# A change to a kernel

A Trainium2 kernel in raw Bass for eight cores. Each change is traced through the code before it is run; then its result is given, and at the end why.

## The inputs

From the reference program:

~~~python
D_MODEL = 1024
BATCH = 8
SEQ = 4096
DEPTH = 1
DA_HEADS = 4
DA_HEAD_DIM = 64
DA_V_DIM = 2 * DA_HEAD_DIM
DA_WIDTH = DA_HEADS * DA_V_DIM
QK_WIDTH = DA_HEADS * 2 * DA_HEAD_DIM
FT_GROUPS = 4
FT_GROUP_DIM = 128
FT_WIDTH = FT_GROUPS * FT_GROUP_DIM
MIX_WIDTH = DA_WIDTH + FT_WIDTH
IN_PROJ_WIDTH = 2 * QK_WIDTH + DA_WIDTH + FT_WIDTH
D_FF = 2816
CONV_WIDTH = 3
Q_BLOCK = 128
EPS = 1e-6
SUBLN_EPS = 1e-5
def setup_inputs(seed: int = 0) -> dict:
    key = jax.random.key(seed)
    ks = jax.random.split(key, 16)
    f32 = jnp.float32
    nrm = lambda k, shape, s: (jax.random.normal(k, shape, f32) * s)
    return {
        "x": jax.random.normal(ks[0], (BATCH, SEQ, D_MODEL), f32),
        "g_mix": 1.0 + nrm(ks[1], (DEPTH, D_MODEL), 0.02),
        "w_in": nrm(ks[2], (DEPTH, D_MODEL, IN_PROJ_WIDTH), D_MODEL ** -0.5),
        "lambda_q1": nrm(ks[3], (DEPTH, DA_HEAD_DIM), 0.1),
        "lambda_k1": nrm(ks[4], (DEPTH, DA_HEAD_DIM), 0.1),
        "lambda_q2": nrm(ks[5], (DEPTH, DA_HEAD_DIM), 0.1),
        "lambda_k2": nrm(ks[6], (DEPTH, DA_HEAD_DIM), 0.1),
        "g_subln": 1.0 + nrm(ks[7], (DEPTH, DA_V_DIM), 0.02),
        "w_ft": nrm(ks[8], (DEPTH, FT_GROUPS, FT_GROUP_DIM, FT_GROUP_DIM), FT_GROUP_DIM ** -0.5),
        "w_out": nrm(ks[9], (DEPTH, MIX_WIDTH, D_MODEL), MIX_WIDTH ** -0.5),
        "g_ffn": 1.0 + nrm(ks[10], (DEPTH, D_MODEL), 0.02),
        "w_up": nrm(ks[11], (DEPTH, D_MODEL, 2 * D_FF), D_MODEL ** -0.5),
        "w_conv": nrm(ks[12], (DEPTH, CONV_WIDTH, 2 * D_FF), CONV_WIDTH ** -0.5),
        "b_conv": nrm(ks[13], (DEPTH, 2 * D_FF), 0.01),
        "w_down": nrm(ks[14], (DEPTH, D_FF, D_MODEL), D_FF ** -0.5),
        "g_final": 1.0 + nrm(ks[15], (D_MODEL,), 0.02),
    }
~~~

## The kernel

This version passes the check below. Parts that the changes do not touch are left out, as marked.

~~~python
import math
from contextlib import ExitStack
import numpy as np
import concourse.bass as bass
import concourse.mybir as mybir
from concourse.bass_utils import run_bass_kernel_spmd
F32 = mybir.dt.float32
BF16 = mybir.dt.bfloat16
F16 = mybir.dt.float16
I32 = mybir.dt.int32
AF = mybir.ActivationFunctionType
ALU = mybir.AluOpType
AX = mybir.AxisListType
S_LEN = 4096
D = 1024
NT = S_LEN // 128
KC = D // 128
NH = 4
DFF = 2816
NCH = DFF // 128
EPS = 1e-6
SUBLN_EPS = 1e-5
LAMBDA_INIT = 0.8 - 0.6 * math.exp(0.0)
SLOPES = [2.0 ** (-8.0 * (h + 1) / NH) for h in range(NH)]
PI_IN = 3.1415925
FT_NORM = 1.0 / math.sqrt(4096.0 * 128.0)
def build_program():
    nc = bass.Bass("TRN2", target_bir_lowering=False, dynamic_dma_scratch_size=8192)
    def dr(n, shp, dt=F32, kind="ExternalInput"):
        return nc.dram_tensor(n, shp, dt, kind=kind).ap()
# ... lines 31 to 44 left out
    wup_s = nc.dram_tensor("wup_s", [NCH, 128, 2 * KC * 128], BF16).ap()
    wdn_s = nc.dram_tensor("wdn_s", [DFF, D], BF16).ap()
    wout_s = nc.dram_tensor("wout_s", [D, D], BF16).ap()
    y_s = nc.dram_tensor("y_s", [64, 128, 512], BF16).ap()
    SB0 = (nc.sbuf_base + 31) // 32 * 32
    MIX_O, CON_O, QT_O, KT_O, R_O = 0, 65536, 67584, 100352, 133120
    def at(name, shape, dt, off):
        return nc.alloc_sbuf_tensor_at(name, shape, dt, offset=SB0 + off)
    with ExitStack() as st:
        def sem(name):
            return st.enter_context(nc.semaphore(name))
# ... lines 56 to 61 left out
        ssF = at("ssF", [128, 8], F32, CON_O + 1536)
        ssE = at("ssE", [128, 4], F32, CON_O + 1568)
        ssq = at("ssqA", [128, 4], F32, CON_O + 1600)
        rden = at("rden", [128, 8], F32, CON_O + 1632)
        ssb = at("ssb", [128, 4], F32, CON_O + 1664)
        R2f = at("R2f", [128, 4], F32, CON_O + 1696)
        fpm = at("fpm", [128, NH, 2, 4], F32, CON_O + 1728)
        T2 = at("T2", [128, 64], BF16, CON_O + 1856)
        R2 = at("R2", [128, 4], I32, CON_O + 1984)
        win_sb = mixT[:, 0:4, :].rearrange("p a (b n) -> p (a b) n", n=2048)
        QT = at("QT", [128, NH, S_LEN], BF16, QT_O)
        KT = at("KT", [128, NH, S_LEN], BF16, KT_O)
        VA = at("VA", [128, NT, NH, 129], BF16, R_O)
        colb = at("colb", [128, NH, 60], F32, R_O + 33024)
        Bt = at("Bt", [128, NH, 2, 256], F16, R_O + 33984)
        ident16 = at("ident16", [128, 128], F16, R_O + 38080)
        G = at("G", [128, 4, 256], BF16, R_O + 38336)
        Qp = at("Qp", [128, 2, 2, 512], BF16, R_O + 73152)
        X_O, H_O, E_O = R_O + 40384, R_O + 56768, R_O + 77248
        NX = 3
# ... lines 82 to 101 left out
        WC = at("WC", [128, 256], F32, QT_O + 2 * 8192 + 7168)
# ... lines 103 to 105 left out
        PH = [at("PH%d" % i, [128, 8, 128], I32, X_O + 4096 * i) for i in range(4)]
        MB = at("MB", [128, 64, 128], BF16, H_O)
        Oul = at("Oul", [128, 3, 3, 387], F32, X_O)
        Zb = [at("Zb0", [128, 512], BF16, X_O + 13952), at("Zb1", [128, 512], BF16, E_O + 8192)]
# ... lines 110 to 112 left out
        Y2 = [at("Y2_%d" % i, [128, 8, 512], BF16, KT_O + 8192 * i) for i in range(3)]
# ... lines 114 to 124 left out
        pt = st.enter_context(nc.psum_tensor("pt", [128, 1024], BF16))
        pa = st.enter_context(nc.psum_tensor("pa", [128, 1024], F32))
        pb = st.enter_context(nc.psum_tensor("pb", [128, 1024], F32))
        pc = st.enter_context(nc.psum_tensor("pc", [128, 1536], F32))
        N_CONST = 5 * 16
        SC128 = 2.0 * PI_IN / 128.0
        SC64 = 2.0 * PI_IN / 64.0
        SC4096 = 2.0 * PI_IN / 4096.0
        s_wupc, s_wdnc, s_woutc, s_wcv = sem("w_upcast"), sem("w_dncast"), sem("w_outcast"), sem("w_conv")
        s_wd, s_wo, s_gffn, s_gfin = sem("w_dn"), sem("w_out"), sem("w_gffn"), sem("w_gfin")
        s_proj, s_evA, s_evD, s_vev, s_xnA = sem("a_proj"), sem("a_evA"), sem("a_evD"), sem("a_vev"), sem("a_xn")
        s_phs, s_ph, s_MB, s_G = sem("d_phs"), sem("d_ph"), sem("d_MB"), sem("d_G")
        s_qz, s_qp, s_qk, s_exp = sem("b_qz"), sem("b_qp"), sem("b_qk"), sem("b_exp")
        s_ptf, s_pte = sem("b_ptf"), sem("b_pte")
        s_yst = [sem("d_yst%d" % i) for i in range(2)]
        s_y2 = [sem("d_y2_%d" % i) for i in range(3)]
        def evicted(n):
            sp, oi = divmod(n, 12)
            if on_scalar(oi):
                return s_evA, 4 * sp + oi // 2 + 1
            return s_evD, 8 * sp + (oi // 2 + 1 if oi < 8 else oi - 8 + 5)
        def on_scalar(oi):
            return oi < 8 and oi % 2 == 0
        NSP = NT // 4
        s_iota0, s_iotaB, s_iotaF, s_const, s_lam, s_lame = sem("a_iota"), sem("a_iotaB"), sem("a_iotaF"), sem("a_const"), sem("a_lam"), sem("a_lame")
        s_pre, s_prep, s_sin, s_wfs, s_gm2 = sem("a_pre"), sem("a_prep"), sem("a_sin"), sem("a_wfs"), sem("a_gm2")
        def phases(e, c):
            if c == 0:
                e.wait_ge(s_xnA, NT)
            if c >= 4:
                e.wait_ge(s_MB, c - 3)
            for i in range(8):
                e.scalar_tensor_tensor(out=PH[c % 4][:, i, :], in0=kp[:], scalar=row[:, 8 * c + i:8 * c + i + 1], in1=offt[:], op0=ALU.mult, op1=ALU.add).then_inc(s_phs, 1)
            e.wait_ge(s_phs, 8 * (c + 1))
            e.tensor_single_scalar(out=PH[c % 4][:], in_=PH[c % 4][:], scalar=4095, op=ALU.bitwise_and).then_inc(s_ph, 1)
        def sines(e, c):
            e.wait_ge(s_ph, c + 1)
            e.activation(out=MB[:, 8 * c:8 * c + 8, :], in_=PH[c % 4][:], func=AF.Sin, scale=SC4096, bias=nbias[:, 0:1]).then_inc(s_MB, 1)
        def projection():
            s_x = [sem("a_x%d" % i) for i in range(NX)]
# ... lines 165 to 170 left out
                def load_x(t):
                    if t >= NX:
                        e.wait_ge(s_xnA, t - NX + 1)
                    e.dma_start(out=xt[t % NX][:], in_=x_d[t * 128:(t + 1) * 128, :]).then_inc(s_x[t % NX], 16)
# ... lines 175 to 185 left out
            def a_pool(e):
# ... lines 187 to 210 left out
                for n in range(2):
                    e.wait_ge(*evicted(12 * n))
                    for c in range(2):
                        rows = slice(c * 64, c * 64 + 64)
                        e.tensor_copy(out=Qp[rows, n, c, :], in_=QT[rows, 0, n * 512:(n + 1) * 512]).then_inc(s_qp, 1)
                e.wait_ge(s_xnA, NT)
                e.dma_start(out=wout_s[:, :], in_=wout_d[:, :]).then_inc(s_woutc, 16)
                for c in range(2):
                    e.dma_start(out=wdn_s[c * (DFF // 2):(c + 1) * (DFF // 2), :], in_=wdn_d[c * (DFF // 2):(c + 1) * (DFF // 2), :]).then_inc(s_wdnc, 16)
            def a_tensor(e):
                e.wait_ge(s_ident, 1)
                for sp in range(NSP + 1):
                    for tt in range(4):
                        t = sp * 4 + tt
                        if sp < NSP:
# ... lines 226 to 228 left out
                            for kc in range(KC):
                                ins = e.transpose(pt[:, kc * 128:(kc + 1) * 128], xn[t % 2][:, kc * 128:(kc + 1) * 128], ident[:])
                            ins.then_inc(s_tr, 1)
                        if sp > 0:
                            hs = (sp - 1) % 2
                            for oi in range(tt * 3, tt * 3 + 3):
# ... lines 235 to 243 left out
                                for kc in range(KC):
                                    ins = e.matmul(pc[:, bank * 512:(bank + 1) * 512], lhsT=win_sb[:, kc, col0:col0 + 128], rhs=hT[hs][:, kc, :], start=(kc == 0), stop=(kc == KC - 1))
                                ins.then_inc(s_proj, 1)
                        if t == 28:
                            e.wait_ge(s_sin, 2)
                            e.wait_ge(s_wfs, 32)
                            for g in range(4):
                                pg = pa if g < 2 else pb
                                for ri in range(2):
                                    c0 = 512 + g % 2 * 256 + ri * 128
                                    ins = e.matmul(pg[:, c0:c0 + 128], lhsT=WC[:, ri * 128:(ri + 1) * 128], rhs=wfs[g // 2][:, g % 2, :], start=True, stop=True)
                            ins.then_inc(s_gm2, 1)
                        if sp < NSP:
                            pv = pa if t % 2 == 0 else pb
# ... lines 258 to 262 left out
                            for kc in range(KC):
                                ins = e.matmul(pv[:, 0:512], lhsT=hT[sp % 2][:, kc, tt * 128:(tt + 1) * 128], rhs=win_sb[:, kc, 1024:1536], start=(kc == 0), stop=(kc == KC - 1))
                            ins.then_inc(s_v, 1)
            def a_scalar(e):
                def statistics(t):
                    c = t % 4
                    e.wait_ge(s_x[t % NX], 16 * (t // NX + 1))
                    if t >= 4:
                        e.wait_ge(s_xnA, t - 3)
                    if t >= 2:
                        e.wait_ge(s_tr, t - 1)
                    e.activation(out=xn[t % 2][:], in_=xt[t % NX][:], func=AF.Square, accum_out=ssq[:, c:c + 1]).then_inc(s_sq, 1)
                    e.wait_ge(s_var, t + 1)
                    e.activation(out=ssq[:, c:c + 1], in_=ssq[:, c:c + 1], func=AF.Ln).then_inc(s_ln, 1)
                    e.wait_ge(s_ln, t + 1)
                    e.activation(out=ssq[:, c:c + 1], in_=ssq[:, c:c + 1], func=AF.Exp, scale=-0.5).then_inc(s_rstd, 1)
                statistics(0)
                for sp in range(NSP + 1):
                    for tt in range(4):
# ... lines 282 to 284 left out
                        if t == 20:
                            e.wait_ge(s_lam, 4)
                            e.activation(out=lams[:, 2:4], in_=lams[:, 0:2], func=AF.Exp).then_inc(s_lame, 1)
                        if t == 26:
                            e.wait_ge(s_prep, 18)
                            for half in range(2):
                                e.activation(out=WC[:, half * 128:(half + 1) * 128], in_=ci2[:, half, :], func=AF.Sin, scale=SC128, bias=nbias[:, 0:1]).then_inc(s_sin, 1)
                            e.activation(out=T2[:], in_=t2_i[:], func=AF.Sin, scale=SC64, bias=nbias[:, 0:1]).then_inc(s_sin, 1)
                        if t == 21:
                            e.wait_ge(s_pre, 1)
# ... lines 295 to 297 left out
                        if sp < NSP:
                            e.wait_ge(s_tr, t + 1)
                            if tt == 0 and sp >= 2:
                                e.wait_ge(s_proj, 12 * (sp - 1))
                            e.activation(out=hT[sp % 2][:, :, tt * 128:(tt + 1) * 128], in_=pt[:].rearrange("p (k n) -> p k n", k=KC), func=AF.Copy).then_inc(s_hT, 1)
                        if sp > 0:
                            for oi in range(tt * 3, tt * 3 + 3):
                                n = (sp - 1) * 12 + oi
                                if on_scalar(oi):
                                    e.wait_ge(s_proj, n + 1)
                                    dst = (QT, KT)[oi // 4]
                                    e.activation(out=dst[:, oi % 4, (sp - 1) * 512:sp * 512], in_=pc[:, n % 3 * 512:(n % 3 + 1) * 512], func=AF.Copy).then_inc(s_evA, 1)
                                    if sp == NSP:
                                        sines(e, oi // 2)
            def a_vector(e):
                def scaled(t):
                    c = t % 4
                    e.wait_ge(s_sq, t + 1)
                    e.tensor_scalar(out=ssq[:, c:c + 1], in0=ssq[:, c:c + 1], scalar1=1.0 / D, scalar2=EPS, op0=ALU.mult, op1=ALU.add).then_inc(s_var, 1)
                    e.wait_ge(s_rstd, t + 1)
                    if t >= 2:
                        e.wait_ge(s_tr, t - 1)
                    e.scalar_tensor_tensor(out=xn[t % 2][:], in0=xt[t % NX][:], scalar=ssq[:, c:c + 1], in1=gmix[:], op0=ALU.mult, op1=ALU.mult).then_inc(s_xnA, 1)
                def constants(part):
                    if part == 0:
                        e.wait_ge(s_iotaB, 1)
# ... lines 324 to 347 left out
                    elif part == 13:
                        e.wait_ge(s_prep, 4)
                        e.tensor_scalar(out=ci[:], in0=ci[:], scalar1=pcol[:, 0:1], scalar2=None, op0=ALU.mult).then_inc(s_prep, 1)
                        e.tensor_scalar(out=ricol[:], in0=pcol[:], scalar1=64.0, scalar2=None, op0=ALU.is_ge).then_inc(s_prep, 1)
                        e.tensor_copy(out=row[:], in_=row_i[:]).then_inc(s_prep, 1)
                        e.tensor_copy(out=p64[:], in_=p64_i[:]).then_inc(s_prep, 1)
                    elif part == 14:
# ... lines 355 to 357 left out
                        e.tensor_scalar(out=offc[:, 0:1], in0=ricol[:], scalar1=-1024.0, scalar2=3072.0, op0=ALU.mult, op1=ALU.add).then_inc(s_prep, 1)
                        e.tensor_scalar(out=offc[:, 1:2], in0=ricol[:], scalar1=3072.0, scalar2=None, op0=ALU.mult).then_inc(s_prep, 1)
                        e.tensor_scalar(out=offc[:, 2:3], in0=ricol[:], scalar1=-16.0, scalar2=48.0, op0=ALU.mult, op1=ALU.add).then_inc(s_prep, 1)
                    elif part == 15:
# ... lines 362 to 368 left out
                        e.tensor_single_scalar(out=t2_i[:], in_=t2_i[:], scalar=63, op=ALU.bitwise_and).then_inc(s_prep, 1)
                    elif part == 22:
                        e.wait_ge(s_gm2, 1)
                        for i, pg in enumerate((pa, pb)):
                            e.tensor_scalar(out=G[:, 2 * i:2 * i + 2, :].rearrange("p g n -> p (g n)"), in0=pg[:, 512:1024], scalar1=FT_NORM, scalar2=None, op0=ALU.mult).then_inc(s_G, 1)
                    elif part == 16:
                        e.wait_ge(s_lame, 1)
                        e.scalar_tensor_tensor(out=lams[:, 4:5], in0=lams[:, 3:4], scalar=-LAMBDA_INIT, in1=lams[:, 2:3], op0=ALU.add, op1=ALU.subtract)
                e.memset(nbias[:], -PI_IN)
                e.wait_ge(s_iota0, 1)
                e.tensor_single_scalar(out=ident[:], in_=iota_i[:], scalar=0, op=ALU.is_equal).then_inc(s_ident, 1)
                e.wait_ge(s_gm, 16)
                scaled(0)
                for sp in range(NSP + 1):
                    for tt in range(4):
                        t = sp * 4 + tt
                        if t + 1 < NT:
                            scaled(t + 1)
                        constants(4 * sp + tt - 8)
# ... lines 388 to 398 left out
                        if sp < NSP:
                            e.wait_ge(s_v, t + 1)
                            pv = pa if t % 2 == 0 else pb
                            e.tensor_copy(out=VA[:, t, :, 0:128], in_=pv[:, 0:512].rearrange("p (h v) -> p h v", h=NH)).then_inc(s_vev, 1)
                        if t == NT - 1:
                            phases(e, 0)
            return a_sync, a_pool, a_tensor, a_scalar, a_vector
        def attention():
            s_av, s_avb, s_oev = sem("b_av"), sem("b_avb"), sem("b_oev")
            s_num, s_nrm, s_ot, s_ss, s_var, s_ln, s_rstd, s_on = (sem("b_" + n) for n in ("num", "nrm", "ot", "ss", "var", "ln", "rstd", "on"))
            ptf = pt[:].bitcast(F32)
            blocks = [(h, r) for h in range(NH) for r in range(8)]
            steps = [(n, h, r, kt) for n, (h, r) in enumerate(blocks) for kt in range(NT)]
            F0 = 24
            def group_of(n, r, kt):
                return 2 * n + (1 if kt >= 4 * r + 2 else 0)
            def closes(r, kt):
                return kt == 4 * r + 1 or kt == NT - 1
            def slot_places(r):
                opening = 4 * r + 2
                return sorted([0, opening] + [k for k in (7, 11, 15, 19, 23) if abs(k - opening) >= 3][:4])
            def unit_at(n, r, kt):
                places = slot_places(r)
                if n < 1 or kt not in places:
                    return None
                if n < F0:
                    u = 6 * (n - 1) + places.index(kt)
                    return None if u >= 128 else ("z" if u % 2 == 0 else "y", u // 2)
                m = 6 * (n - F0) + places.index(kt)
                return None if m >= 32 else ("f", m)
            TURN = 28
            uses = []
            for n, h, r, kt in steps:
                if unit_at(n, r, kt):
                    uses.append(unit_at(n, r, kt))
                if n >= 1 and kt == TURN:
                    uses.append(("turn", n - 1))
            uses.append(("turn", len(blocks) - 1))
            use_no = {u: i for i, u in enumerate(uses)}
            def combine_places(r):
                return {0: (4, 8, 12, 16), 1: (2, 8, 12, 16), 2: (2, 4, 6, 12)}.get(r, (2, 4, 6, 9))
            def acc_ap(idx):
                o0 = (idx // 3) * 512 + (idx % 3) * 129
                return pc[:, o0:o0 + 129]
            def oul(t, idx):
                return Oul[:, t, idx // 3, (idx % 3) * 129:(idx % 3) * 129 + 129]
            def oul_rows(i0):
                return Oul[:, 0, :, :].rearrange("p b v -> p (b v)")[:, i0 * 129:(i0 + 4) * 129].rearrange("p (j v) -> p j v", j=4)[:, :, 0:128]
            def out_cols(m):
                q, g = divmod(m, 4)
                return mixT[:, 4 + g, :].rearrange("p (kb kq) -> p kb kq", kq=64)[:, :, q * 8:(q + 1) * 8]
            def b_sync(e):
                e.dma_start(out=wcv[:, 0:3, :], in_=wconv_d.rearrange("t (c p) -> p t c", p=128), allow_slow_non_contiguous=True).then_inc(s_wcv, 16)
                e.dma_start(out=wcv[:, 3, :], in_=bconv_d.rearrange("(c p) -> p c", p=128), allow_slow_non_contiguous=True).then_inc(s_wcv, 16)
                for b in range(64):
                    e.wait_ge(s_pte, use_no[("y", b)] + 1)
                    e.dma_start(out=y_s[b, :, :], in_=Yb[b % 2][:]).then_inc(s_yst[b % 2], 16)
                for i in range(2):
                    e.wait_ge(s_yst[i], 16 * 32)
                src = y_s.rearrange("b (r k) c -> r b k c", r=2)
                for q in range(8):
                    if q < 3:
                        e.wait_ge(s_qk, 8 * NT * (q + 1))
                    else:
                        e.wait_ge(s_ptf, use_no[("f", 4 * q - 9)] + 1)
                    for ro in range(2):
                        e.dma_start(out=Y2[q % 3][ro * 64:(ro + 1) * 64, :, :], in_=src[ro, :, q * 8:(q + 1) * 8, :]).then_inc(s_y2[q % 3], 16)
            def b_pool(e):
                for n, (h, r) in enumerate(blocks):
                    if n >= 2:
                        e.wait_ge(s_qk, NT * (n - 1))
                        for c in range(2):
                            rows = slice(c * 64, c * 64 + 64)
                            e.tensor_copy(out=Qp[rows, n % 2, c, :], in_=QT[rows, h, r * 512:(r + 1) * 512]).then_inc(s_qp, 1)
            def turn(e, m):
                e.wait_ge(s_on, 4 * (m + 1))
                e.wait_ge(s_pte, use_no[("turn", m)])
                for j in range(4):
                    ins = e.transpose(pt[:, j * 128:(j + 1) * 128], on_t[:, j, :], ident[:])
                ins.then_inc(s_ptf, 1)
            def turn_last(e):
                turn(e, len(blocks) - 1)
            def b_tensor(e):
                def qk(si):
                    n, h, r, kt = steps[si]
                    a = kt - 4 * r
                    wrong = {0: (0, 128, 0, 128), 1: (0, 256, 0, 0), 2: (256, 512, 1, 0), 3: (384, 512, 1, 0)}.get(a)
                    ps = pa if si % 2 == 0 else pb
                    if kt == 0:
                        e.wait_ge(s_qp, 2 * (n + 1))
                    if si >= 2:
                        e.wait_ge(s_exp, si - 1)
                    for c in range(2):
                        ins = e.matmul(ps[:, c * 512:(c + 1) * 512], lhsT=KT[:, h, kt * 128:(kt + 1) * 128], rhs=Qp[:, n % 2, c, :], start=True, stop=wrong is None)
                    if wrong is not None:
                        lo, hi, side, m0 = wrong
                        for c in range(2):
                            ins = e.matmul(ps[:, c * 512 + lo:c * 512 + hi], lhsT=ident16[:], rhs=Bt[:, h, side, m0:m0 + hi - lo], start=False, stop=True)
                    ins.then_inc(s_qk, 1)
                def av(si):
                    n, h, r, kt = steps[si]
                    g = group_of(n, r, kt)
                    opens = kt == 0 or kt == 4 * r + 2
                    e.wait_ge(s_exp, si + 1)
                    for c in range(2):
                        for j in range(4):
                            idx = c * 4 + j
                            if opens and idx % 3 == 0 and g >= 1:
                                e.wait_ge(s_oev, 3 * (g - 1) + idx // 3 + 1)
                            ins = e.matmul(acc_ap(idx), lhsT=Eb[:, si % 3, c, j * 128:(j + 1) * 128], rhs=VA[:, kt, h, :], start=(opens and idx % 3 == 0), stop=(closes(r, kt) and idx in (2, 5, 7)))
                            if closes(r, kt) and idx in (2, 5):
                                ins.then_inc(s_avb, 1)
                    ins.then_inc(s_av, 1)
                def unit(kind, i):
                    e.wait_ge(s_pte, use_no[(kind, i)])
                    if kind == "z":
                        for g in range(4):
                            for ri in range(2):
                                ins = e.matmul(ptf[ri * 64:(ri + 1) * 64, g * 128:(g + 1) * 128], lhsT=mixT[:, 4 + g, i:S_LEN:64], rhs=G[:, g, ri * 128:(ri + 1) * 128], start=(g == 0), stop=(g == 3))
                    elif kind == "y":
                        ins = e.matmul(ptf, lhsT=MB[:, i, :], rhs=Zb[i % 2][:], start=True, stop=True)
                    else:
                        q, g = divmod(i, 4)
                        e.wait_ge(s_y2[q % 3], 32 * (q // 3 + 1))
                        for k in range(8):
                            ins = e.matmul(ptf[:, k * 64:(k + 1) * 64], lhsT=Y2[q % 3][:, k, g * 128:(g + 1) * 128], rhs=T2[:], start=(k == 0), stop=(k == 7))
                    ins.then_inc(s_ptf, 1)
                e.wait_ge(s_evA, 4 * NSP)
                e.wait_ge(s_evD, 8 * NSP)
                e.wait_ge(s_vev, NT)
                e.wait_ge(s_qz, 2)
                e.wait_ge(s_G, 2)
                qk(0)
                qk(1)
                e.wait_ge(s_MB, 8)
                for si, (n, h, r, kt) in enumerate(steps):
                    if si + 2 < len(steps):
                        qk(si + 2)
                    if unit_at(n, r, kt):
                        unit(*unit_at(n, r, kt))
                    av(si)
                    if kt == TURN and n >= 1:
                        turn(e, n - 1)
            def b_scalar(e):
                def rstd(m):
                    e.wait_ge(s_var, m + 1)
                    e.activation(out=ssb[:], in_=ssb[:], func=AF.Ln).then_inc(s_ln, 1)
                    e.wait_ge(s_ln, m + 1)
                    e.activation(out=ssb[:], in_=ssb[:], func=AF.Exp, scale=-0.5).then_inc(s_rstd, 1)
                e.wait_ge(s_proj, 12 * NSP)
                for c in range(4, 8):
                    sines(e, c)
                for si, (n, h, r, kt) in enumerate(steps):
                    a = kt - 4 * r
                    ps = pa if si % 2 == 0 else pb
                    e.wait_ge(s_qk, si + 1)
                    if si >= 3:
                        e.wait_ge(s_av, si - 2)
                    e.activation(out=Eb[:, si % 3, :, :].rearrange("p c n -> p (c n)"), in_=ps[:, 0:1024], func=AF.Exp, bias=colb[:, h, a + 28:a + 29], scale=0.125).then_inc(s_exp, 1)
                    if kt == 22 and n >= 1:
                        rstd(n - 1)
                rstd(len(blocks) - 1)
            def combine_part(e, m, part):
                h, r = blocks[m]
                if part == 0:
                    e.wait_ge(s_oev, 6 * (m + 1))
                    for idx in range(8):
                        e.tensor_scalar(out=oul(0, idx), in0=oul(0, idx), scalar1=fpm[:, h, 0, idx % 4:idx % 4 + 1], scalar2=None, op0=ALU.mult).then_inc(s_num, 1)
                elif part == 1:
                    for idx in range(8):
                        e.wait_ge(s_num, 16 * m + idx + 1)
                        e.scalar_tensor_tensor(out=oul(0, idx), in0=oul(1 + m % 2, idx), scalar=fpm[:, h, 1, idx % 4:idx % 4 + 1], in1=oul(0, idx), op0=ALU.mult, op1=ALU.add).then_inc(s_num, 1)
                elif part == 2:
                    e.wait_ge(s_num, 16 * (m + 1))
                    e.reciprocal(out=rden[:], in_=Oul[:, 0, :, :].rearrange("p b v -> p (b v)")[:, 128:1032:129]).then_inc(s_nrm, 1)
                    e.wait_ge(s_nrm, 9 * m + 1)
                    for idx in range(8):
                        e.tensor_scalar(out=oul(0, idx)[:, 0:128], in0=oul(0, idx)[:, 0:128], scalar1=rden[:, idx:idx + 1], scalar2=None, op0=ALU.mult).then_inc(s_nrm, 1)
                else:
                    e.wait_ge(s_nrm, 9 * (m + 1))
                    e.scalar_tensor_tensor(out=oul_rows(0), in0=oul_rows(4), scalar=lams[:, 4:5], in1=oul_rows(0), op0=ALU.mult, op1=ALU.add).then_inc(s_ot, 1)
                    e.wait_ge(s_ot, m + 1)
                    for j in range(4):
                        o_j = oul(0, j)[:, 0:128]
                        e.scalar_tensor_tensor(out=oul(0, 4 + j)[:, 0:128], in0=o_j, scalar=1.0, in1=o_j, op0=ALU.mult, op1=ALU.mult, accum_out=ssb[:, j:j + 1]).then_inc(s_ss, 1)
                    e.wait_ge(s_ss, 4 * (m + 1))
                    e.tensor_scalar(out=ssb[:], in0=ssb[:], scalar1=1.0 / 128, scalar2=SUBLN_EPS, op0=ALU.mult, op1=ALU.add).then_inc(s_var, 1)
            def combine(e, m):
                for part in range(4):
                    combine_part(e, m, part)
            def scaled_rows(e, m):
                e.wait_ge(s_rstd, m + 1)
                if m >= 1:
                    e.wait_ge(s_ptf, use_no[("turn", m - 1)] + 1)
                for j in range(4):
                    e.scalar_tensor_tensor(out=on_t[:, j, :], in0=oul(0, j)[:, 0:128], scalar=ssb[:, j:j + 1], in1=gsub[:], op0=ALU.mult, op1=ALU.mult).then_inc(s_on, 1)
            def rows_out(e, m):
                h, r = blocks[m]
                e.wait_ge(s_ptf, use_no[("turn", m)] + 1)
                e.tensor_copy(out=mixT[:, h, r * 512:(r + 1) * 512], in_=pt[:, 0:512]).then_inc(s_pte, 1)
            def b_vector(e):
                def unit_out(kind, i):
                    e.wait_ge(s_ptf, use_no[(kind, i)] + 1)
                    if kind == "z":
                        e.tensor_copy(out=Zb[i % 2][:], in_=ptf).then_inc(s_pte, 1)
                    elif kind == "y":
                        if i >= 2:
                            e.wait_ge(s_yst[i % 2], 16 * (i // 2))
                        e.tensor_copy(out=Yb[i % 2][:], in_=ptf).then_inc(s_pte, 1)
                    else:
                        e.tensor_copy(out=out_cols(i), in_=ptf.rearrange("p (k n) -> p n k", k=8)).then_inc(s_pte, 1)
                phases(e, 7)
                e.wait_ge(s_MB, 8)
                for si, (n, h, r, kt) in enumerate(steps):
                    if closes(r, kt):
                        g = group_of(n, r, kt)
                        if kt == NT - 1:
                            t = 0
                            if n >= 1:
                                e.wait_ge(s_on, 4 * n)
                        else:
                            t = 1 + n % 2
                            if n >= 2:
                                e.wait_ge(s_num, 16 * (n - 1))
                        for bk in range(3):
                            w_ = 387 if bk < 2 else 258
                            if bk < 2:
                                e.wait_ge(s_avb, 2 * g + bk + 1)
                            else:
                                e.wait_ge(s_av, si + 1)
                            e.tensor_copy(out=Oul[:, t, bk, 0:w_], in_=pc[:, bk * 512:bk * 512 + w_]).then_inc(s_oev, 1)
                    if unit_at(n, r, kt):
                        unit_out(*unit_at(n, r, kt))
                    if n >= 1:
                        for part, place in enumerate(combine_places(r)):
                            if kt == place:
                                combine_part(e, n - 1, part)
                        if kt == 26:
                            scaled_rows(e, n - 1)
                        if kt == TURN:
                            rows_out(e, n - 1)
            return (b_sync, b_pool, b_tensor, b_scalar, b_vector), (steps, blocks, uses, use_no, turn_last, combine, scaled_rows, rows_out)
        def mlp(steps, blocks, uses, use_no, turn_last, combine, scaled_rows, rows_out):
            NB = 8
            HU = 2 * NCH
# ... lines 644 to 650 left out
            HEAD = 5
            up_buf = (pc, pa, pb)
            def fronts_of(b):
                return list(range(4 * b + HEAD, min(4 * b + HEAD + 4, NT)))
            def banks(q):
                return up_buf[q % 3][:, 0:1024].rearrange("p (h n) -> p h n", h=2)
            def f_sync(e):
                def load_wup(n):
                    if n >= 3:
                        e.wait_ge(s_up, 2 * (n - 2))
                    e.dma_start(out=wup[n % 3][:].rearrange("p a k c -> p (a k c)"), in_=wup_s[n % NCH, :, :]).then_inc(s_wup[n % 3], 16)
                def load_x(T):
                    if T >= NX1:
                        e.wait_ge(s_y[T % NX1], 16 * (T // NX1))
                    e.dma_start(out=x1[:, T % NX1, :], in_=x_d[T * 128:(T + 1) * 128, :]).then_inc(s_x[T % NX1], 16)
                def store_y(g):
                    e.wait_ge(s_yn, g + 1)
                    e.dma_start(out=y_d[g * 128:(g + 1) * 128, :], in_=x1[:, g % NX1, :]).then_inc(s_y[g % NX1], 16)
                e.wait_ge(s_qp, 2 * 16)
                e.wait_ge(s_woutc, 16)
                for c in range(4):
                    e.dma_start(out=Wout[:, 2 * c:2 * c + 2, :], in_=wout_s[c * 256:(c + 1) * 256, :].rearrange("(k p) n -> p k n", p=128)).then_inc(s_wo, 16)
                e.wait_ge(s_qp, 2 * 24)
                e.wait_ge(s_wupc, 16 * 2 * KC)
                load_wup(0)
                load_wup(1)
                e.wait_ge(s_ptf, use_no[("f", 31)] + 1)
                for T in range(HEAD):
                    load_x(T)
                e.wait_ge(s_qk, len(steps))
                e.dma_start(out=gffn[:], in_=gffn_d.partition_broadcast(128)).then_inc(s_gffn, 16)
                e.wait_ge(s_pte, len(uses))
                e.dma_start(out=gfin[:], in_=gfin_d.partition_broadcast(128)).then_inc(s_gfin, 16)
                for b in range(NB):
# ... lines 685 to 699 left out
                for slot in range(NX1):
                    e.wait_ge(s_y[slot], 16 * len(range(slot, NT, NX1)))
            def f_pool(e):
                e.wait_ge(s_wdnc, 32)
                e.wait_ge(s_pte, len(uses))
                for i in range(NCH):
                    e.dma_start(out=Wdn[:, i, :], in_=wdn_s[i * 128:(i + 1) * 128, :]).then_inc(s_wd, 16)
                for u in range(NB * NCH):
                    b, i = divmod(u, NCH)
                    if i == 0 and b >= 1:
                        e.wait_ge(s_down, 8 * b)
                    e.wait_ge(s_silu, u + 1)
                    e.wait_ge(s_cnv, 4 * (u + 1))
                    e.tensor_tensor(out=aT[:, i, :], in0=tgv[u % 3][:, 0, :, :].rearrange("p h n -> p (h n)"), in1=tgv[u % 3][:, 1, :, :].rearrange("p h n -> p (h n)"), op=ALU.mult).then_inc(s_aT, 1)
            def f_tensor(e):
                def out_proj(T):
                    pp = pa if T % 2 == 0 else pb
                    if T >= 2:
                        e.wait_ge(s_x1, T - 1)
                    for half in range(2):
                        for kc in range(KC):
                            ins = e.matmul(pp[:, half * 512:(half + 1) * 512], lhsT=mixT[:, kc, T * 128:(T + 1) * 128], rhs=Wout[:, kc, half * 512:(half + 1) * 512], start=(kc == 0), stop=(kc == KC - 1))
                    ins.then_inc(s_outp, 1)
                def turn(T):
                    e.wait_ge(s_xn, T + 1)
                    if T >= 1:
                        e.wait_ge(s_h2T, T)
                    else:
                        e.wait_ge(s_pte, len(uses))
                    for kc in range(KC):
                        ins = e.transpose(pt[:, kc * 128:(kc + 1) * 128], xn2[T % 2][:, kc * 128:(kc + 1) * 128], ident[:])
                    ins.then_inc(s_tr, 1)
                def up(b, i, gv):
                    q = 2 * i + gv
# ... lines 734 to 738 left out
                    for half in range(2):
                        if i == 0 and gv == 0:
                            e.wait_ge(s_h2T, 4 * b + 3 if half == 0 else min(4 * b + 5, NT))
                        lo, hi = b * 512 + half * 256 - 1, b * 512 + half * 256 + 257
                        o = 0
# ... lines 744 to 749 left out
                def down(g):
                    b, j = divmod(g, 4)
                    if g >= 1:
                        e.wait_ge(s_res, g)
                    for half in range(2):
                        for i in range(NCH):
                            if j == 0 and half == 0:
                                e.wait_ge(s_aT, b * NCH + i + 1)
                            ins = e.matmul(pc[:, half * 512:(half + 1) * 512], lhsT=aT[:, i, j * 128:(j + 1) * 128], rhs=Wdn[:, i, half * 512:(half + 1) * 512], start=(i == 0), stop=(i == NCH - 1))
                        ins.then_inc(s_down, 1)
# ... lines 760 to 794 left out
                def square(T):
                    e.wait_ge(s_x1, T + 1)
                    if T >= 2:
                        e.wait_ge(s_tr, T - 1)
                    c = T % 8
                    e.activation(out=xn2[T % 2][:], in_=x1[:, T % NX1, :], func=AF.Square, accum_out=ssF[:, c:c + 1]).then_inc(s_sq, 1)
                    e.wait_ge(s_var, T + 1)
                    e.activation(out=ssF[:, c:c + 1], in_=ssF[:, c:c + 1], func=AF.Ln).then_inc(s_ln, 1)
                    e.wait_ge(s_ln, T + 1)
                    e.activation(out=ssF[:, c:c + 1], in_=ssF[:, c:c + 1], func=AF.Exp, scale=-0.5).then_inc(s_rstd, 1)
                def transposed(T):
                    e.wait_ge(s_tr, T + 1)
                    e.activation(out=mixT[:, :, T * 128:(T + 1) * 128], in_=pt[:].rearrange("p (k m) -> p k m", k=KC), func=AF.Copy).then_inc(s_h2T, 1)
                def final_rstd(g):
                    j = g % 4
                    e.wait_ge(s_res, g + 1)
                    if g >= 4:
                        e.wait_ge(s_yn, g - 3)
                    e.activation(out=junkF[:], in_=x1[:, g % NX1, :], func=AF.Square, accum_out=ssE[:, j:j + 1]).then_inc(s_sqE, 1)
                    e.wait_ge(s_varE, g + 1)
                    e.activation(out=ssE[:, j:j + 1], in_=ssE[:, j:j + 1], func=AF.Ln).then_inc(s_lnE, 1)
                    e.wait_ge(s_lnE, g + 1)
                    e.activation(out=ssE[:, j:j + 1], in_=ssE[:, j:j + 1], func=AF.Exp, scale=-0.5).then_inc(s_rstdE, 1)
                def silu(u):
                    e.wait_ge(s_cnv, 4 * u + 2)
                    e.activation(out=tgv[u % 3][:, 0, :, :], in_=tgv[u % 3][:, 0, :, :], func=AF.Silu).then_inc(s_silu, 1)
# ... lines 821 to 848 left out
                def residual(T):
                    pp = pa if T % 2 == 0 else pb
                    xs = x1[:, T % NX1, :]
                    e.wait_ge(s_x[T % NX1], 16 * (T // NX1 + 1))
                    e.wait_ge(s_outp, T + 1)
                    e.tensor_tensor(out=xs, in0=xs, in1=pp[:], op=ALU.add).then_inc(s_x1, 1)
                def normed(T):
                    xs = x1[:, T % NX1, :]
                    c = T % 8
                    e.wait_ge(s_sq, T + 1)
                    e.tensor_scalar(out=ssF[:, c:c + 1], in0=ssF[:, c:c + 1], scalar1=1.0 / D, scalar2=EPS, op0=ALU.mult, op1=ALU.add).then_inc(s_var, 1)
                    e.wait_ge(s_rstd, T + 1)
                    e.scalar_tensor_tensor(out=xn2[T % 2][:], in0=xs, scalar=ssF[:, c:c + 1], in1=gffn[:], op0=ALU.mult, op1=ALU.mult).then_inc(s_xn, 1)
# ... lines 862 to 916 left out
        def sync(e):
            a_sync(e)
            b_sync(e)
            f_sync(e)
        def pool(e):
            a_pool(e)
            b_pool(e)
            f_pool(e)
        def tensor(e):
            a_tensor(e)
            b_tensor(e)
            f_tensor(e)
        def scalar(e):
            a_scalar(e)
            b_scalar(e)
            f_scalar(e)
        def vector(e):
            a_vector(e)
            b_vector(e)
            f_vector(e)
# ... lines 937 to 943 left out
def kernel(**inputs):
    nc = build_program()
    x = np.asarray(inputs["x"], dtype=np.float32)
    B = x.shape[0]
# ... lines 948 to 961 left out
~~~

## The check

Each version is built for the chip and then run in the instruction-level simulator with its race detector on. The run must end, and the outputs must be finite and agree with the reference within bounds. A version can fail by a data race, a semaphore race, a deadlock, NaN or inf, wrong values, a read of memory that it has not written, or a refusal by the build. The simulator fills memory that was never written with NaN and refuses most reads of bytes that still belong to an earlier tile.

## Change 1, to the kernel above

~~~diff
--- before.py
+++ after.py
@@ -68,6 +68,7 @@
         fpm = at("fpm", [128, NH, 2, 4], F32, CON_O + 1728)
         T2 = at("T2", [128, 64], BF16, CON_O + 1856)
         R2 = at("R2", [128, 4], I32, CON_O + 1984)
+        mhalf = at("mhalf", [128, 4], F32, CON_O + 2016)
         win_sb = mixT[:, 0:4, :].rearrange("p a (b n) -> p (a b) n", n=2048)
         QT = at("QT", [128, NH, S_LEN], BF16, QT_O)
         KT = at("KT", [128, NH, S_LEN], BF16, KT_O)
@@ -136,6 +137,7 @@
         s_phs, s_ph, s_MB, s_G = sem("d_phs"), sem("d_ph"), sem("d_MB"), sem("d_G")
         s_qz, s_qp, s_qk, s_exp = sem("b_qz"), sem("b_qp"), sem("b_qk"), sem("b_exp")
         s_ptf, s_pte = sem("b_ptf"), sem("b_pte")
+        s_mhalf = sem("w_mhalf")
         s_yst = [sem("d_yst%d" % i) for i in range(2)]
         s_y2 = [sem("d_y2_%d" % i) for i in range(3)]
         def evicted(n):
@@ -375,6 +377,7 @@
                         e.wait_ge(s_lame, 1)
                         e.scalar_tensor_tensor(out=lams[:, 4:5], in0=lams[:, 3:4], scalar=-LAMBDA_INIT, in1=lams[:, 2:3], op0=ALU.add, op1=ALU.subtract)
                 e.memset(nbias[:], -PI_IN)
+                e.memset(mhalf[:], -0.5).then_inc(s_mhalf, 1)
                 e.wait_ge(s_iota0, 1)
                 e.tensor_single_scalar(out=ident[:], in_=iota_i[:], scalar=0, op=ALU.is_equal).then_inc(s_ident, 1)
                 e.wait_ge(s_gm, 16)
@@ -405,38 +408,40 @@
             return a_sync, a_pool, a_tensor, a_scalar, a_vector
         def attention():
             s_av, s_avb, s_oev = sem("b_av"), sem("b_avb"), sem("b_oev")
-            s_num, s_nrm, s_ot, s_ss, s_var, s_ln, s_rstd, s_on = (sem("b_" + n) for n in ("num", "nrm", "ot", "ss", "var", "ln", "rstd", "on"))
+            s_num, s_nrm, s_ot, s_ss, s_var, s_rstd, s_on = (sem("b_" + n) for n in ("num", "nrm", "ot", "ss", "var", "rstd", "on"))
             ptf = pt[:].bitcast(F32)
             blocks = [(h, r) for h in range(NH) for r in range(8)]
             steps = [(n, h, r, kt) for n, (h, r) in enumerate(blocks) for kt in range(NT)]
-            F0 = 24
+            F0 = 23
             def group_of(n, r, kt):
                 return 2 * n + (1 if kt >= 4 * r + 2 else 0)
             def closes(r, kt):
                 return kt == 4 * r + 1 or kt == NT - 1
-            def slot_places(r):
-                opening = 4 * r + 2
-                return sorted([0, opening] + [k for k in (7, 11, 15, 19, 23) if abs(k - opening) >= 3][:4])
-            def unit_at(n, r, kt):
-                places = slot_places(r)
-                if n < 1 or kt not in places:
+            def slot_places(r, count):
+                free = [k for k in range(TURN) if not 4 * r - 2 <= k <= 4 * r + 1]
+                return [free[i * len(free) // count] for i in range(count)]
+            def piece_at(n, r, kt):
+                count = 9 if n < F0 else 20
+                places = slot_places(r, count)
+                if kt not in places:
                     return None
                 if n < F0:
-                    u = 6 * (n - 1) + places.index(kt)
-                    return None if u >= 128 else ("z" if u % 2 == 0 else "y", u // 2)
-                m = 6 * (n - F0) + places.index(kt)
-                return None if m >= 32 else ("f", m)
+                    b, k = divmod(9 * n + places.index(kt), 3)
+                    return None if b >= 64 else (("z", b), 0, 1) if k == 0 else (("y", b), k - 1, 2)
+                m, k = divmod(20 * (n - F0) + places.index(kt), 4)
+                return None if m >= 32 else (("f", m), k, 4)
             TURN = 28
             uses = []
             for n, h, r, kt in steps:
-                if unit_at(n, r, kt):
-                    uses.append(unit_at(n, r, kt))
+                at_kt = piece_at(n, r, kt)
+                if at_kt and at_kt[1] == 0:
+                    uses.append(at_kt[0])
                 if n >= 1 and kt == TURN:
                     uses.append(("turn", n - 1))
             uses.append(("turn", len(blocks) - 1))
             use_no = {u: i for i, u in enumerate(uses)}
-            def combine_places(r):
-                return {0: (4, 8, 12, 16), 1: (2, 8, 12, 16), 2: (2, 4, 6, 12)}.get(r, (2, 4, 6, 9))
+            def combine_places():
+                return range(2, 18, 2)
             def acc_ap(idx):
                 o0 = (idx // 3) * 512 + (idx % 3) * 129
                 return pc[:, o0:o0 + 129]
@@ -464,12 +469,22 @@
                     for ro in range(2):
                         e.dma_start(out=Y2[q % 3][ro * 64:(ro + 1) * 64, :, :], in_=src[ro, :, q * 8:(q + 1) * 8, :]).then_inc(s_y2[q % 3], 16)
             def b_pool(e):
+                def rstd(m, copies=2 * len(blocks)):
+                    e.wait_ge(s_qp, copies)
+                    e.wait_ge(s_var, m + 1)
+                    e.tensor_tensor(out=ssb[:], in0=ssb[:], in1=mhalf[:], op=ALU.pow).then_inc(s_rstd, 1)
+                e.wait_ge(s_mhalf, 1)
                 for n, (h, r) in enumerate(blocks):
                     if n >= 2:
                         e.wait_ge(s_qk, NT * (n - 1))
+                        if n >= 3:
+                            e.wait_ge(s_rstd, n - 2)
                         for c in range(2):
                             rows = slice(c * 64, c * 64 + 64)
                             e.tensor_copy(out=Qp[rows, n % 2, c, :], in_=QT[rows, h, r * 512:(r + 1) * 512]).then_inc(s_qp, 1)
+                        rstd(n - 2, 2 * (n + 1))
+                rstd(len(blocks) - 2)
+                rstd(len(blocks) - 1)
             def turn(e, m):
                 e.wait_ge(s_on, 4 * (m + 1))
                 e.wait_ge(s_pte, use_no[("turn", m)])
@@ -509,20 +524,24 @@
                             if closes(r, kt) and idx in (2, 5):
                                 ins.then_inc(s_avb, 1)
                     ins.then_inc(s_av, 1)
-                def unit(kind, i):
-                    e.wait_ge(s_pte, use_no[(kind, i)])
+                def piece(unit, k, count):
+                    kind, i = unit
+                    if k == 0:
+                        e.wait_ge(s_pte, use_no[unit])
                     if kind == "z":
                         for g in range(4):
                             for ri in range(2):
                                 ins = e.matmul(ptf[ri * 64:(ri + 1) * 64, g * 128:(g + 1) * 128], lhsT=mixT[:, 4 + g, i:S_LEN:64], rhs=G[:, g, ri * 128:(ri + 1) * 128], start=(g == 0), stop=(g == 3))
                     elif kind == "y":
-                        ins = e.matmul(ptf, lhsT=MB[:, i, :], rhs=Zb[i % 2][:], start=True, stop=True)
+                        ins = e.matmul(ptf[:, k * 256:(k + 1) * 256], lhsT=MB[:, i, :], rhs=Zb[i % 2][:, k * 256:(k + 1) * 256], start=(k == 0), stop=(k == 1))
                     else:
                         q, g = divmod(i, 4)
-                        e.wait_ge(s_y2[q % 3], 32 * (q // 3 + 1))
-                        for k in range(8):
-                            ins = e.matmul(ptf[:, k * 64:(k + 1) * 64], lhsT=Y2[q % 3][:, k, g * 128:(g + 1) * 128], rhs=T2[:], start=(k == 0), stop=(k == 7))
-                    ins.then_inc(s_ptf, 1)
+                        if k == 0:
+                            e.wait_ge(s_y2[q % 3], 32 * (q // 3 + 1))
+                        for j in (2 * k, 2 * k + 1):
+                            ins = e.matmul(ptf[:, j * 64:(j + 1) * 64], lhsT=Y2[q % 3][:, j, g * 128:(g + 1) * 128], rhs=T2[:], start=(j == 0), stop=(j == 7))
+                    if k == count - 1:
+                        ins.then_inc(s_ptf, 1)
                 e.wait_ge(s_evA, 4 * NSP)
                 e.wait_ge(s_evD, 8 * NSP)
                 e.wait_ge(s_vev, NT)
@@ -534,17 +553,12 @@
                 for si, (n, h, r, kt) in enumerate(steps):
                     if si + 2 < len(steps):
                         qk(si + 2)
-                    if unit_at(n, r, kt):
-                        unit(*unit_at(n, r, kt))
+                    if piece_at(n, r, kt):
+                        piece(*piece_at(n, r, kt))
                     av(si)
                     if kt == TURN and n >= 1:
                         turn(e, n - 1)
             def b_scalar(e):
-                def rstd(m):
-                    e.wait_ge(s_var, m + 1)
-                    e.activation(out=ssb[:], in_=ssb[:], func=AF.Ln).then_inc(s_ln, 1)
-                    e.wait_ge(s_ln, m + 1)
-                    e.activation(out=ssb[:], in_=ssb[:], func=AF.Exp, scale=-0.5).then_inc(s_rstd, 1)
                 e.wait_ge(s_proj, 12 * NSP)
                 for c in range(4, 8):
                     sines(e, c)
@@ -555,28 +569,28 @@
                     if si >= 3:
                         e.wait_ge(s_av, si - 2)
                     e.activation(out=Eb[:, si % 3, :, :].rearrange("p c n -> p (c n)"), in_=ps[:, 0:1024], func=AF.Exp, bias=colb[:, h, a + 28:a + 29], scale=0.125).then_inc(s_exp, 1)
-                    if kt == 22 and n >= 1:
-                        rstd(n - 1)
-                rstd(len(blocks) - 1)
             def combine_part(e, m, part):
                 h, r = blocks[m]
-                if part == 0:
+                some = range(4 * (part % 2), 4 * (part % 2) + 4)
+                if part < 2:
                     e.wait_ge(s_oev, 6 * (m + 1))
-                    for idx in range(8):
+                    for idx in some:
                         e.tensor_scalar(out=oul(0, idx), in0=oul(0, idx), scalar1=fpm[:, h, 0, idx % 4:idx % 4 + 1], scalar2=None, op0=ALU.mult).then_inc(s_num, 1)
-                elif part == 1:
-                    for idx in range(8):
+                elif part < 4:
+                    for idx in some:
                         e.wait_ge(s_num, 16 * m + idx + 1)
                         e.scalar_tensor_tensor(out=oul(0, idx), in0=oul(1 + m % 2, idx), scalar=fpm[:, h, 1, idx % 4:idx % 4 + 1], in1=oul(0, idx), op0=ALU.mult, op1=ALU.add).then_inc(s_num, 1)
-                elif part == 2:
-                    e.wait_ge(s_num, 16 * (m + 1))
-                    e.reciprocal(out=rden[:], in_=Oul[:, 0, :, :].rearrange("p b v -> p (b v)")[:, 128:1032:129]).then_inc(s_nrm, 1)
-                    e.wait_ge(s_nrm, 9 * m + 1)
-                    for idx in range(8):
+                elif part < 6:
+                    if part == 4:
+                        e.wait_ge(s_num, 16 * (m + 1))
+                        e.reciprocal(out=rden[:], in_=Oul[:, 0, :, :].rearrange("p b v -> p (b v)")[:, 128:1032:129]).then_inc(s_nrm, 1)
+                        e.wait_ge(s_nrm, 9 * m + 1)
+                    for idx in some:
                         e.tensor_scalar(out=oul(0, idx)[:, 0:128], in0=oul(0, idx)[:, 0:128], scalar1=rden[:, idx:idx + 1], scalar2=None, op0=ALU.mult).then_inc(s_nrm, 1)
-                else:
+                elif part == 6:
                     e.wait_ge(s_nrm, 9 * (m + 1))
                     e.scalar_tensor_tensor(out=oul_rows(0), in0=oul_rows(4), scalar=lams[:, 4:5], in1=oul_rows(0), op0=ALU.mult, op1=ALU.add).then_inc(s_ot, 1)
+                else:
                     e.wait_ge(s_ot, m + 1)
                     for j in range(4):
                         o_j = oul(0, j)[:, 0:128]
@@ -584,7 +598,7 @@
                     e.wait_ge(s_ss, 4 * (m + 1))
                     e.tensor_scalar(out=ssb[:], in0=ssb[:], scalar1=1.0 / 128, scalar2=SUBLN_EPS, op0=ALU.mult, op1=ALU.add).then_inc(s_var, 1)
             def combine(e, m):
-                for part in range(4):
+                for part in range(8):
                     combine_part(e, m, part)
             def scaled_rows(e, m):
                 e.wait_ge(s_rstd, m + 1)
@@ -627,10 +641,11 @@
                             else:
                                 e.wait_ge(s_av, si + 1)
                             e.tensor_copy(out=Oul[:, t, bk, 0:w_], in_=pc[:, bk * 512:bk * 512 + w_]).then_inc(s_oev, 1)
-                    if unit_at(n, r, kt):
-                        unit_out(*unit_at(n, r, kt))
+                    at_kt = piece_at(n, r, kt)
+                    if at_kt and at_kt[1] == at_kt[2] - 1:
+                        unit_out(*at_kt[0])
                     if n >= 1:
-                        for part, place in enumerate(combine_places(r)):
+                        for part, place in enumerate(combine_places()):
                             if kt == place:
                                 combine_part(e, n - 1, part)
                         if kt == 26:
~~~

### Trace

1. The hunks, in diff order.
 - `mhalf`, 16 bytes at CON_O+2016.
 - A new semaphore `s_mhalf`.
 - A Vector `memset` of `mhalf` to -0.5.
 - Attention loses `s_ln`; `F0` becomes 23; `slot_places`/`piece_at` replace `unit_at`; `uses` records a unit at its first piece; `combine_places` becomes 2,4,…,16.
 - `b_pool` gains `rstd`, a `pow` on `ssb`.
 - `unit` becomes `piece` in `b_tensor`; y and f are split.
 - `b_scalar` loses its `rstd`.
 - `combine_part` goes from four parts to eight.
 - `b_vector` evicts at a unit's last piece.

2. `mhalf` space. `R2` ends at 1984+16 = 2000, and `mhalf` covers 2016..2032. `QT_O - CON_O` is 67584-65536 = 2048, so it fits before QT. Some names in lines 56 to 61 and 82 to 101 are left out; no printed tile touches these bytes. The memset increments `s_mhalf`, and Pool runs `e.wait_ge(s_mhalf, 1)` before its first `pow`. The bytes are written before they are read.

3. Do the piece counts work? `TURN` is assigned after the functions are defined but before the first call, so the closure resolves. For r=0, `free` drops 0,1 and holds 26 values, with places 2,4,7,10,13,16,19,22,25. For r=3 it drops 10..13 and holds 24; with 20 places, i*24//20 gives distinct entries. For r=7 it drops 26,27. In z/y, index 9n+i divided by 3 gives three whole (z,y,y) triples a block; b=63 takes indices 189..191, in block 21. In f, 20 pieces make five whole units a block; 32 units take 128 pieces, blocks 23 to 29. No unit straddles a block, and every place is below 28, so no `turn` falls inside a unit.

4. Is the pt bank safe with split units? `pt` is 1024 bf16, one 2 KiB bank. The y piece k=0 has `start=True` over columns 0..255; k=1 has `start=False` over 256..511. The Trainium skill's PSUM page says a first_mm matmul clears the bits of the whole bank over the quadrants it writes, so k=1 finds clear bits and overwrites. All 128 partitions are covered. Between the pieces Tensor issues only `qk` (pa, pb) and `av` (pc). For f, start is at j=0 only, in piece 0, and later j fall on disjoint clear columns. The same clearing makes the split sound.

5. Eviction order. `use_no` counts a unit at its first piece, `s_ptf` rises at its last. The last condition is `k == count - 1`, and Vector uses `at_kt[1] == at_kt[2] - 1`: z (0,1), y (1,2), f (3,4) agree. For z0, use 0: Vector waits s_ptf 1 and raises s_pte to 1; y0 waits s_pte 1 at k=0, so Zb[0] is written and the bank is free. Piece k=1 follows that same wait. z2 overwrites Zb[0] only after s_ptf of z2, and the skill's TensorE page says matmuls complete in program order, so y0 has read it.

6. Units now run in block 0. Is everything ready? Tensor waits `s_G` 2, `s_evA`, `s_evD` and `s_MB` 8 before the loop. Zb0 at X_O+13952 overlaps PH[3] (X_O+12288..16384); Vector's `e.wait_ge(s_MB, 8)` follows the sine that reads it. Yb's definition is left out; its first write follows those waits too.

7. The DRAM leg. y63 ends in block 21; `b_sync` then loads Y2 q=0 after s_qk 256, q=1 after 512, q=2 after 768. f0 to f4 in block 23 need q=0 and 1. f8 (q=2) is pieces 32..35, block 24 place index 12; qk(767) was issued at step 765. q=3 waits for f3, the last reader of slot 0. No circular wait appears. `out_cols` overwrites mixT[4..7] from block 23, after the last z.

8. Pool `rstd` and its waits. n=2: s_qk 32, copies to s_qp 6, then `rstd(0)` waits s_qp 6 and s_var 1; Vector gives s_var 1 in block 1 at kt=16, and at kt=26 waits s_rstd 1. n=3: s_qk 64, s_rstd 1 (already issued), copies, `rstd(1)`. n=31: `rstd(29)` waits s_var 30, made in block 30. After the loop `rstd(30)` and `rstd(31)` wait 31 and 32 with s_qp 64. Could Pool's block starve Qp? Copies for block n precede `rstd(n-2)`, and the copies for n+1 wait only for block n-1 to finish its qk. The final `combine` call sits in f_vector, left out; b_pool reaches `rstd(31)` before `f_pool`, so it does not depend on anything f_pool issues.

9. `ssb` hazards and operands. Vector's `s_var` increment is on the tensor_scalar after the `s_ss` wait; Pool writes after it, and scaled_rows waits `s_rstd, m + 1`. The next accumulator writes come after that wait in Vector's stream. Pool's operands are all SBUF fp32 [128,4]; each core reads its own partitions. The base, mean square plus 1e-5, is positive, so the -0.5 power is finite. The Trainium skill does not say whether GpSimd takes `pow`; this remains a small build risk. The removed Ln/Exp took its `s_var`, `s_ln` and `s_rstd` handling with it; no printed attention line waits on `s_ln` any more.

10. Eight combine parts. Parts 0,1 give s_num 16m+8; part 2 waits 16m+1..4, part 3 waits 16m+5..8, ending at 16m+16. Part 4 waits 16(m+1), runs the reciprocal, then waits 9m+1; part 5 follows the same wait in the stream; the total is 9(m+1), which part 6 waits for. Part 7 waits s_ot. Can a close land between parts and overwrite? For r=3, kt=13 writes slot 1+n%2, while the combine reads 1+(n-1)%2 and slot 0. Slot 0 is rewritten at kt=31 after s_on 4n. The other slot waits s_num 16(n-1), satisfied by block n-1's parts. Each overwrite is covered.

11. Block-end stall. Vector at kt=26 waits for Pool, which needs only s_var from kt=16 and earlier s_qk. Tensor at kt=28 waits s_on. For r=7, a first piece waits on an eviction at an earlier Vector step. No cycle closes.

12. Forecast. No fault was found. The riskiest new access is Pool's in-place write of `ssb`; `e.wait_ge(s_var, m + 1)` and scaled_rows' `e.wait_ge(s_rstd, m + 1)` close it. Remaining doubt is `pow` on GpSimd and unseen tile offsets. A pass is expected.

Verdict before the run: it passes the check (chance of passing: 85 in 100).

### Result

The version passed the check.

## Why change 1 passed

A near version deadlocked:

~~~text
DeadlockException: Deadlock detected!
simulate(): machine quiescent with 5 timeline(s) still parked — deadlock:
  Core 0: PE waits for DVE, DVE waits for PE.
  Core 0: PE is stuck at I-13678 (EventSemaphore, just before kernel.py:492): b_pte (Sem122) is 154 and must be >= 155. DVE I-33527 (TensorCopy, kernel.py:612) would add 1, but comes 1 instruction after I-33526, where DVE is stuck; 37 more instructions would add to it.
  Core 0: DVE is stuck at I-33526 (EventSemaphore, just before kernel.py:612): b_ptf (Sem121) is 154 and must be >= 156. PE I-13682 (Matmult, kernel.py:492) would add 1, but comes 4 instructions after I-13678, where PE is stuck; 37 more instructions would add to it.
[cut]
~~~

From that version to this one:

~~~diff
--- before.py
+++ after.py
@@ -419,8 +419,8 @@
                 return kt == 4 * r + 1 or kt == NT - 1
             def slot_places(r, count):
-                free = [k for k in range(NT) if not 4 * r - 2 <= k <= 4 * r + 1 and k not in (28, 29)]
+                free = [k for k in range(TURN) if not 4 * r - 2 <= k <= 4 * r + 1]
                 return [free[i * len(free) // count] for i in range(count)]
             def piece_at(n, r, kt):
-                count = 9 if n < F0 else 18
+                count = 9 if n < F0 else 20
                 places = slot_places(r, count)
                 if kt not in places:
@@ -429,5 +429,5 @@
                     b, k = divmod(9 * n + places.index(kt), 3)
                     return None if b >= 64 else (("z", b), 0, 1) if k == 0 else (("y", b), k - 1, 2)
-                m, k = divmod(18 * (n - F0) + places.index(kt), 4)
+                m, k = divmod(20 * (n - F0) + places.index(kt), 4)
                 return None if m >= 32 else (("f", m), k, 4)
             TURN = 28
~~~

The riskiest place is the sharing of the single `pt` bank between split units and `turn`. A unit takes its number in `uses` at its first piece, but is evicted only at its last. A `turn` between those pieces would wait for an eviction that Vector reaches after its own `rows_out`.

Two things prevent that: `for k in range(TURN)` keeps every place below 28, and 20 pieces make five whole `f` units of 4 per block. Nine pieces likewise make three whole z, y, y triples.

The near version had neither. With 18 pieces, block 23 held `f` 0 to 3 and the first two pieces of unit 4. There r = 7, `free` had 28 entries, and those pieces fell at kt 24 and 30, around the turn at 28. The uses before unit 4 number 128 + 22 + 4 = 154, so that unit is use 154 and the turn is use 155.

`turn` waits for `s_pte` 155, while `rows_out` waits for `s_ptf` 156. The message shows both counters at 154 with exactly those targets. Neither edit alone would do, by the code (not run): with 18 pieces below 28 the unit still crosses into block 24, and with 20 pieces over `range(NT)` its last piece falls at kt 30. The deciding rule comes from the code's wait counts, and the message confirms it.

On a chip. No chip run of this version is shown, and a pass in the simulator leaves that open.

The trace in hindsight. The forecast was right. Step 3 decided it: "No unit straddles a block" and every place is below 28, "so no `turn` falls inside a unit". Those are the conditions that the near version broke.

Step 8 is false where it says the copies for n+1 "wait only for block n-1 to finish its qk". They also wait for `s_rstd` n-1 and stand behind `rstd(n-2)` on Pool. That wait is fed by `s_var` n-1, made in block n-1 at kt 16, so nothing starves.

The pass settles the doubt whether this build and simulator take `pow` on Pool. The tile offsets in left-out lines, noted in step 2, and the final `combine` in `f_vector`, in step 8, rested on unprinted code.

To carry over. When work that shares one PSUM bank is split into pieces and numbered at its first piece, check that no other numbered user of the bank falls between first and last piece, and that the pieces per block divide into whole units.
